# A change to a kernel

A Trainium2 kernel in raw Bass for eight cores. Each change is traced through the code before it is run; then its result is given, and at the end why.

## The inputs

From the reference program:

~~~python
D_MODEL = 1024
BATCH = 32
SEQ = 2048
DEPTH = 1
DEC_BATCH = 32
DEC_SEQ = 32
PAST_LEN = 4096
CHUNK = 64
D_MIX = D_MODEL
D_LRU = D_MIX // 2
D_CONV = D_MIX - D_LRU
LRU_HEADS = 8
LRU_HEAD_DIM = D_LRU // LRU_HEADS
LRU_CONV_W = 4
LRU_C = 8.0
CM_KERNEL = 31
D_FF = ((8 * D_MODEL // 3 + 127) // 128) * 128
N_MOD = 9
EPS = 1e-6
ADA_SCALE = 0.02
kernel_name = "hybrid_rglru_conformer_stream_step"
def setup_inputs(seed: int = 0) -> dict:
    key = jax.random.key(seed)
    ks = jax.random.split(key, 40)
    def nrm(k, shape, scale):
        return jax.random.normal(k, shape, jnp.float32) * scale
    def gain(k, shape):
        return 1.0 + 0.1 * jax.random.normal(k, shape, jnp.float32)
    u = jax.random.uniform(ks[21], (DEPTH, D_LRU), jnp.float32, minval=0.9, maxval=0.999)
    a_base = u ** (1.0 / LRU_C)
    lru_lambda = jnp.log(a_base) - jnp.log1p(-a_base)
    return {
        "x_prompt": nrm(ks[0], (BATCH, SEQ, D_MODEL), 1.0),
        "x_sample": nrm(ks[1], (DEC_BATCH, DEC_SEQ, D_MODEL), 1.0),
        "state_lru_h": nrm(ks[2], (DEPTH, DEC_BATCH, D_LRU), 0.5),
        "state_lru_conv": nrm(ks[3], (DEPTH, DEC_BATCH, LRU_CONV_W - 1, D_LRU), 1.0),
        "state_cm_conv": nrm(ks[4], (DEPTH, DEC_BATCH, CM_KERNEL - 1, D_CONV), 1.0),
        "c_prompt": nrm(ks[5], (BATCH, D_MODEL), 1.0),
        "c_sample": nrm(ks[6], (DEC_BATCH, D_MODEL), 1.0),
        "w_ada": nrm(ks[7], (DEPTH, D_MODEL, N_MOD * D_MODEL), ADA_SCALE),
        "b_ada": nrm(ks[8], (DEPTH, N_MOD * D_MODEL), 0.01),
        "ffn1_g": gain(ks[9], (DEPTH, D_MODEL)),
        "ffn1_wg": nrm(ks[10], (DEPTH, D_MODEL, D_FF), D_MODEL ** -0.5),
        "ffn1_wu": nrm(ks[11], (DEPTH, D_MODEL, D_FF), D_MODEL ** -0.5),
        "ffn1_wd": nrm(ks[12], (DEPTH, D_FF, D_MODEL), D_FF ** -0.5),
        "mix_g": gain(ks[13], (DEPTH, D_MODEL)),
        "w_in": nrm(ks[14], (DEPTH, D_MODEL, 2 * D_LRU + 2 * D_CONV), D_MODEL ** -0.5),
        "lru_conv_w": nrm(ks[15], (DEPTH, LRU_CONV_W, D_LRU), LRU_CONV_W ** -0.5),
        "lru_conv_b": nrm(ks[16], (DEPTH, D_LRU), 0.01),
        "lru_wa": nrm(ks[17], (DEPTH, LRU_HEADS, LRU_HEAD_DIM, LRU_HEAD_DIM), LRU_HEAD_DIM ** -0.5),
        "lru_ba": nrm(ks[18], (DEPTH, D_LRU), 0.01),
        "lru_wx": nrm(ks[19], (DEPTH, LRU_HEADS, LRU_HEAD_DIM, LRU_HEAD_DIM), LRU_HEAD_DIM ** -0.5),
        "lru_bx": nrm(ks[20], (DEPTH, D_LRU), 0.01),
        "lru_lambda": lru_lambda,
        "cm_dw_w": nrm(ks[22], (DEPTH, CM_KERNEL, D_CONV), CM_KERNEL ** -0.5),
        "cm_dw_b": nrm(ks[23], (DEPTH, D_CONV), 0.01),
        "cm_ln_g": gain(ks[24], (DEPTH, D_CONV)),
        "cm_ln_b": nrm(ks[25], (DEPTH, D_CONV), 0.01),
        "out_g_lru": gain(ks[26], (DEPTH, D_LRU)),
        "out_g_conv": gain(ks[27], (DEPTH, D_CONV)),
        "w_out": nrm(ks[28], (DEPTH, D_MIX, D_MODEL), D_MIX ** -0.5),
        "ffn2_g": gain(ks[29], (DEPTH, D_MODEL)),
        "ffn2_wg": nrm(ks[30], (DEPTH, D_MODEL, D_FF), D_MODEL ** -0.5),
        "ffn2_wu": nrm(ks[31], (DEPTH, D_MODEL, D_FF), D_MODEL ** -0.5),
        "ffn2_wd": nrm(ks[32], (DEPTH, D_FF, D_MODEL), D_FF ** -0.5),
        "final_g": gain(ks[33], (D_MODEL,)),
    }
~~~

## The kernel

This version passes the check below. Parts that the changes do not touch are left out, as marked.

~~~python
import contextlib
import numpy as np
import concourse.bass as bass
import concourse.mybir as mybir
from concourse.bass_utils import run_bass_kernel_spmd
F32 = mybir.dt.float32
BF16 = mybir.dt.bfloat16
AF = mybir.ActivationFunctionType
ALU = mybir.AluOpType
NCORES = 8
D = 1024
DFF = 2816
NJ = DFF // 128
DL = 512
SEQ = 2048
DSEQ = 32
NPT = 4 * SEQ
NST = 4 * DSEQ
NTOK = NPT + NST
# ... lines 20 to 26 stand in the diff
        h.append(x)
        i = len(h) - 1
        while i and h[i] < h[(i - 1) >> 1]:
# ... lines 30 to 58 left out
        def f(*a, **kw):
            self.rec.append((name, a, kw))
            return _FakeIns()
        return f
def _esz(ap):
    return 2 if ap.dtype == BF16 else 4
def _free(ap):
    n = 1
    for d in ap.shape[1:]:
        n *= int(d)
    return n
class Bank:
    probe = None
# ... lines 72 to 81 left out
class Prog:
    ENGS = ('pe', 'act', 'dve', 'pool', 'sp')
    TBL = {AF.Sqrt: ('sqrt_and_others',), AF.Silu: ('silu_and_others',),
# ... lines 85 to 91 left out
        self.ops = []
# ... lines 93 to 96 left out
        self.coll = None
        self.free = {'m': [3, 4, 5], 's': [6]}
    def sb(self, name, shape, dt, off):
        return self.nc.alloc_sbuf_tensor_at(name, list(shape), dt, offset=self.base + off)
    def bytes_of(self, ap):
# ... lines 102 to 112 left out
        if rng is None:
            lo = ap.offset * es
            hi = lo + sum(abs(s) * (c - 1) for s, c in dims) * es + es
# ... lines 116 to 130 left out
        for x in starts:
            lo = rng[0] + (e0 + x) * es
            hi = lo + span * es
            toks.update(range(lo // gr, (hi - 1) // gr + 1))
        return [('s' if small else 'S', g) for g in toks], self.quad(p0, dims[0][1])
    def tokens(self, aps):
        d = {}
        for ap in aps:
            if ap.tensor.name not in self.untracked:
                toks, m = self.bytes_of(ap)
                for t in toks:
                    d[t] = d.get(t, 0) | m
        return d.items()
    @staticmethod
    def quad(p0, n):
        m = 0
        for q in range(p0 // 32, (p0 + n - 1) // 32 + 1):
            m |= 1 << q
        return m
    def add(self, eng, fn, grp=None, cost=None, lat=None, bat=None):
        if self.coll is not None:
            Bank.probe = set()
            fn(_FakeEng())
            for b in Bank.probe:
                b.uses += 1
            self.coll.append((eng, fn, dict(grp=grp, cost=cost, lat=lat, bat=bat), Bank.probe))
            Bank.probe = None
            return None
        fk = _FakeEng()
        fn(fk)
        idx = len(self.ops)
        outs, ins = [], []
        c = l = 0.0
        tbl = None
        dma = False
        for name, a, kw in fk.rec:
            o1, i1 = [], []
            for i, v in enumerate(a):
                if isinstance(v, bass.AP):
                    (o1 if i == 0 else i1).append(v)
            for k, v in kw.items():
                if isinstance(v, bass.AP):
                    (o1 if k in ('out', 'accum_out') else i1).append(v)
            if kw.get('accum_op') is not None:
                i1.extend(o1)
            dma = name.startswith('dma_start')
# ... lines 177 to 180 left out
            if name == 'activation':
                tbl = self.TBL.get(kw.get('func'), tbl)
        deps = set()
        ops = self.ops
# ... lines 185 to 191 left out
        for t, m in self.tokens(outs):
            e = self.track.setdefault(t, ([], []))
            for w, wm in e[0]:
                if wm & m:
                    deps.add(w)
            for r, rm in e[1]:
                if rm & m:
                    deps.add(r)
            outtok.append((e, m))
        for e, m in outtok:
            kr = [(r, rm & ~m) for r, rm in e[1] if rm & ~m]
            kw_ = [(w, wm & ~m) for w, wm in e[0] if wm & ~m]
            if grp is not None:
                kw_ += [(w, wm & m) for w, wm in e[0] if wm & m and ops[w]['grp'] == grp]
            e[0][:] = kw_ + [(idx, m)]
            e[1][:] = kr
        deps.discard(idx)
        if grp is not None:
            deps = {d for d in deps if ops[d]['grp'] != grp}
        ops.append(dict(eng=eng, fn=fn, deps=deps, dma=dma, grp=grp, cost=cost or c, lat=lat or l, tbl=tbl, bat=bat))
        return idx
    def fits_banks(self, entry):
        need = [b.pool for b in entry[3] if b.b is None]
        return all(need.count(x) <= len(self.free[x]) for x in need)
    def put(self, entry):
        eng, fn, kw, bs = entry
        for b in bs:
            if b.b is None:
                b.b = self.free[b.pool].pop(0)
        self.add(eng, fn, **kw)
        for b in bs:
            b.uses -= 1
            if not b.uses:
                self.free[b.pool].append(b.b)
    def cost(self, eng, name, a, kw, outs, ins):
        out = outs[0] if outs else None
# ... lines 228 to 265 stand in the diff
        n = len(ops)
        bats = {}
        for i, o in enumerate(ops):
            if o['bat'] is not None:
                bats.setdefault(o['bat'], []).append(i)
        for b in bats.values():
            for i in b[1:]:
                ops[b[0]]['deps'] |= {d for d in ops[i]['deps'] if d not in b}
        users = [[] for _ in range(n)]
        ndep = [0] * n
        for i, o in enumerate(ops):
            ndep[i] = len(o['deps'])
            for d in o['deps']:
                users[d].append(i)
# ... lines 280 to 287 left out
        dmafree = 0.0
# ... lines 289 to 296 left out
        while left:
# ... lines 298 to 322 left out
            if e == 'act' and lasttbl is not None:
                i = min(av)
                if not self.fits(ops[i], lasttbl) and st - rt[i] < 3000.0:
# ... lines 326 to 329 left out
                    elif soon:
# ... lines 331 to 334 left out
                        av.append(i)
# ... lines 336 to 339 left out
            o = ops[i]
            c = o['cost']
            if e == 'act' and not self.fits(o, lasttbl):
                c += 1300.0
                lasttbl = o['tbl'][0]
                o['load'] = lasttbl
            tfree[e] = st + c
            if o['dma']:
                xfer = o['lat'] - 2200.0
                dmafree = max(dmafree, st + c) + xfer
                fin = dmafree + 2200.0
            else:
                fin = st + c + o['lat']
            o['st'] = st
            self.order[e].append(i)
            self.gorder.append(i)
            done[i] = 1
            left -= 1
            for u in users[i]:
                if fin > rt[u]:
                    rt[u] = fin
# ... lines 361 to 368 left out
    def fits(o, tbl):
        return o['tbl'] is None or tbl in o['tbl']
    def emit(self, stack):
        nc = self.nc
        ops = self.ops
# ... lines 374 to 396 left out
        for i in self.gorder:
            o = ops[i]
            e = o['eng']
            kn = known[e]
            need = {}
            dneed = {}
            for d in o['deps']:
                p = ops[d]
                if p['dma']:
                    if dknown[e].get(p['sem'], 0) < p['val']:
                        if dneed.get(p['sem'], (0, 0))[0] < p['val']:
# ... lines 408 to 415 left out
            for s, (v, d) in dneed.items():
                dknown[e][s] = v
                o['waits'].append(d)
# ... lines 419 to 421 left out
            for f, d in sorted(need.items(), key=lambda x: -ops[x[1]]['st']):
# ... lines 423 to 426 left out
                o['waits'].append(d)
# ... lines 428 to 445 left out
        def run(en, eng):
            for i in self.order[en]:
                o = ops[i]
                for d in o['waits']:
                    p = ops[d]
                    if p['dma']:
                        eng.wait_ge(dsem[p['sem']], p['val'])
                    else:
                        eng.wait_ge(esem[p['eng']], p['val'])
                if o.get('load'):
                    eng.preload_act_table_set(o['load'])
                ins = o['fn'](eng)
                if o['dma']:
                    ins.then_inc(dsem[o['sem']], 16)
                elif o.get('used'):
                    ins.then_inc(esem[en], 1)
            if en == 'sp':
                for s, v in sorted(dcnt.items()):
                    eng.wait_ge(dsem[s], v)
# ... lines 465 to 477 left out
        def _(e):
            run('sp', e)
def build_program():
    nc = bass.Bass("TRN2", target_bir_lowering=False)
    S = Prog(nc)
    es = contextlib.ExitStack()
    def din(name, shape):
        a = nc.dram_tensor(name, list(shape), F32, kind="ExternalInput").ap()
        S.untracked.add(a.tensor.name)
        return a
    def dout(name, shape):
        a = nc.dram_tensor(name, list(shape), F32, kind="ExternalOutput").ap()
        S.untracked.add(a.tensor.name)
        return a
    def dint(name, shape, dt=F32):
# ... lines 493 to 504 stand in the diff
    wabd = din("wabd", [128, 2 * 4 * 128])
    dstkd = din("dstkd", [128, 16 * 8 * 32])
    cmhd = din("cmhd", [128, 4 * 120])
    lchd = din("lchd", [128, 4 * 16])
    yd = dout("yd", [128, 8 * NTOK])
    o_h = dout("o_h", [128, 4 * NSEQ])
    o_lc = dout("o_lc", [128, 4 * NSEQ * 3])
    o_cm = dout("o_cm", [128, 4 * NSEQ * 30])
    def segs_of(c0, n):
# ... lines 514 to 531 stand in the diff
        home.append((t, c0 - FT[t][0]))
    x1d = [dint("x1_%d" % t, [128, 8 * n]) for t, (c0, n) in enumerate(FT)]
    hmd = [dint("hm_%d" % t, [128, 8 * n], BF16) for t, (c0, n) in enumerate(FT)]
    wguB = dint("wguB", [NJ, 128, 2 * 8 * 128], BF16)
    wddB = dint("wddB", [8, 128, NJ * 128], BF16)
    winB = dint("winB", [16, 128, 8 * 128], BF16)
    woutB = dint("woutB", [128, 8 * D], BF16)
    cud = [dint("cu_%d" % s, [128, 4, 31 + (SEQ if s < 4 else DSEQ)], BF16) for s in range(NSEQ)]
    PS = [es.enter_context(nc.psum_tensor("ps%d" % i, [128, 512], F32)) for i in range(8)]
    for i in range(8):
        S.banks[PS[i].name] = i
    so = [0]
    def small(name, shape, dt):
        n = int(np.prod(shape[1:])) * (2 if dt == BF16 else 4)
# ... lines 546 to 554 left out
    cT = small("cT", [128, 8, NSEQ], BF16)
# ... lines 556 to 563 left out
    S.add('sp', lambda e: e.dma_start(out=cTf[:], in_=cTd.rearrange("p (k s) -> p k s", k=8)))
    S.add('sp', lambda e: e.dma_start(out=badT[:], in_=badd))
    S.add('sp', lambda e: e.dma_start(out=g3T[:], in_=g3d.rearrange("p (k s) -> p k s", k=3)))
    S.add('sp', lambda e: e.dma_start(out=fgT[:], in_=fgd))
    S.add('dve', lambda e: e.memset(ones[:], 1.0))
    for i, v in enumerate((EPS, 1.0, -0.6931471805599453)):
        S.add('dve', lambda e, i=i, v=v: e.memset(epsc[:, i:i + 1], v))
    S.add('act', lambda e: e.activation(out=cT[:], in_=cTf[:], func=AF.Silu))
    W0 = SMALL
    class Lay:
        def __init__(self, off):
            self.off = off
        def __call__(self, name, shape, dt):
            n = int(np.prod(shape[1:])) * (2 if dt == BF16 else 4)
            o = self.off
            self.off += (n + 63) & ~63
            assert S.base + W0 + self.off <= nc.sbuf_usable_end, (name, self.off)
# ... lines 581 to 594 stand in the diff
        bias = badT[:, kk * 8:kk * 8 + 8].unsqueeze(2).to_broadcast([128, 8, 8])
        dst = (AB_B, AB_A, AB_G)[role][:, k3]
        S.add('dve', lambda e: e.tensor_tensor(out=dst, in0=src, in1=bias, op=ALU.add))
        if role == 1:
            S.add('dve', lambda e: e.scalar_tensor_tensor(
                out=dst, in0=dst, scalar=1.0, in1=g3T[:, k3, :].unsqueeze(2).to_broadcast([128, 8, 8]), op0=ALU.add, op1=ALU.mult))
        elif role == 2 and k3 != 1:
            S.add('dve', lambda e: e.tensor_scalar(out=dst, in0=dst, scalar1=0.5, scalar2=None, op0=ALU.mult))
    bid = [0]
    def rstd(out, ps, n):
        bid[0] += 1
        b = bid[0]
        S.add('act', lambda e: e.activation(out=out, in_=ps() if callable(ps) else ps, func=AF.Ln, scale=1.0 / n, bias=epsc[:, 0:1]), bat=b)
        S.add('act', lambda e: e.activation(out=out, in_=out, func=AF.Exp, scale=-0.5), bat=b)
    def hprime(out, x, rs, k3, k, segs):
        for (s, o, n, _) in segs:
# ... lines 611 to 616 left out
    def resid(x, ps, k3, k, segs):
        for (s, o, n, _) in segs:
            S.add('dve', lambda e, s=s, o=o, n=n: e.scalar_tensor_tensor(
                out=x[:, o:o + n], in0=(ps() if callable(ps) else ps)[:, o:o + n], scalar=AB_G[:, k3, k, s:s + 1], in1=x[:, o:o + n],
                op0=ALU.mult, op1=ALU.add))
    def mmg(out, pairs, start=True, stop=True):
        def f(e):
            o = out() if callable(out) else out
            for i, (l, r) in enumerate(pairs):
                x = e.matmul(o, lhsT=l, rhs=r, start=start and i == 0, stop=stop and i == len(pairs) - 1)
            return x
        S.add('pe', f)
    LA = Lay(0)
    Wgu = LA("Wgu", [128, NJ, 2, 8, 128], BF16)
    Wd = LA("Wd", [128, 8, NJ, 128], BF16)
    ACT0 = LA.off
    hT1 = LA("hT1", [128, 8, NT], BF16)
    aT1 = LA("aT1", [128, NJ, NT], BF16)
    XA = [LA("XA%d" % i, [128, 8, NT], F32) for i in range(2)]
    sg1 = [LA("sgA%d" % i, [128, NT], BF16) for i in range(2)]
# ... lines 637 to 644 stand in the diff
    CMZ = S.sb("CMZ", [128, 4, 31], BF16, stg + 1920 + 1024)
    def loadx(t):
        c0, n = FT[t]
        S.add('sp', lambda e: e.dma_start(out=XA[t % 2][:, :, 0:n], in_=kn(xd[:, 8 * c0:8 * (c0 + n)], n)))
    def sumsq(x, k, n, bank, sq):
        q = sq[k % len(sq)]
        S.add('act', lambda e: e.activation(out=q[:, 0:n], in_=x, func=AF.Square))
        mmg(PS[bank][:, 0:n], [(ones[:], q[:, 0:n])], k == 0, k == 7)
    def stats1(t):
        n = FT[t][1]
        for k in range(8):
            sumsq(XA[t % 2][:, k, 0:n], k, n, 6, sq1)
        rstd(rs1[:, 0:n], PS[6][:, 0:n], D)
    def hp1(t):
        for k in range(8):
            hprime(hT1[:, k], XA[t % 2][:, k], rs1, 0, k, segs_of(*FT[t]))
    def hm1(t):
        n = FT[t][1]
        rstd(rs1[:, 0:n], PS[7][:, 0:n], D)
        for k in range(8):
# ... lines 665 to 673 stand in the diff
    S.add('pool', lambda e: e.memset(CMZ[:], 0.0))
    S.add('pool', lambda e: e.memset(CMB[:], 0.0))
# ... lines 676 to 678 left out
    for s in range(4):
        S.add('sp', lambda e, s=s: e.dma_start(out=cud[s][:, :, 0:31], in_=CMZ[:]))
        S.add('sp', lambda e, s=s: e.dma_start(out=cud[4 + s][:, :, 0:31], in_=CMB[:, :, s, :]))
    for a in range(2):
        S.add('dve', lambda e, a=a: e.tensor_scalar(out=der[:, :, a], in0=V5T[:, :, 5 + a], scalar1=0.5, scalar2=None, op0=ALU.mult))
    S.add('act', lambda e: e.activation(out=der[:, :, 2], in_=V5T[:, :, 7], func=AF.Exp, scale=-1.0), bat='d')
    S.add('act', lambda e: e.activation(out=der[:, :, 2], in_=der[:, :, 2], func=AF.Ln, bias=epsc[:, 1:2]), bat='d')
    S.add('dve', lambda e: e.tensor_scalar(out=der[:, :, 3], in0=der[:, :, 2], scalar1=-4.0, scalar2=None, op0=ALU.mult))
# ... lines 687 to 706 stand in the diff
    ps1 = [0, 1, 2, 3, 4]
    def bank1():
        nb[0] += 1
        return PS[ps1[nb[0] % 5]]
    for t in range(NF):
        c0, nt = FT[t]
        X = XA[t % 2]
        for kk in kinds.get(t, ()):
            mod_kind(kk, slab1, 5)
        for j in range(NJ):
            if j == 2 and t > 0:
                hm1(t - 1)
            if j == 3 and t + 1 < NF:
                loadx(t + 1)
            if j == 12 and t + 1 < NF:
                stats1(t + 1)
            if t >= 2 and j % 6 == 5 and casts:
                o, i = casts.pop()
                S.add('pool', lambda e, o=o, i=i: e.dma_start(out=o, in_=i))
            pg, pu = bank1(), bank1()
            mmg(pg[:, 0:nt], [(Wgu[:, j, 0, k, :], hT1[:, k, 0:nt]) for k in range(8)])
            mmg(pu[:, 0:nt], [(Wgu[:, j, 1, k, :], hT1[:, k, 0:nt]) for k in range(8)])
            sj = sg1[j % 2]
            S.add('act', lambda e, pg=pg, sj=sj, nt=nt: e.activation(out=sj[:, 0:nt], in_=pg[:, 0:nt], func=AF.Silu))
            S.add('dve', lambda e, j=j, pu=pu, sj=sj, nt=nt: e.tensor_tensor(
# ... lines 732 to 739 stand in the diff
            sumsq(X[:, m, 0:nt], m, nt, 7, sq1)
            if m % 4 == 3:
# ... lines 742 to 747 stand in the diff
    Wab = LB("Wab", [128, 2, 4, 128], BF16)
    Dst = LB("Dst", [128, 16, 8, 32], BF16)
# ... lines 750 to 755 left out
    TI = LB("TI", [128, 4, MN], F32)
    GL = LB("GL", [128, 4, MN], F32)
# ... lines 758 to 764 stand in the diff
    vq = LB("vq", [128, 4, MN], BF16)
    RS = [LB("RS%d" % i, [128, MN], F32) for i in range(3)]
# ... lines 767 to 769 left out
    Wout = LB("Wout", [128, 8, D], BF16)
# ... lines 771 to 774 left out
    aT2 = LB("aT2", [128, NJ, NT], BF16)
    X2 = [LB("X2_%d" % i, [128, 8, NT], F32) for i in range(2)]
# ... lines 777 to 780 left out
    for m in (0, 2, 12 // 2 * 2, 8, 4, 6, 14, 10):
        S.add('sp', lambda e, m=m: e.dma_start(out=Win[:, m:m + 2], in_=winB[m:m + 2].rearrange("m p (k n) -> p m k n", k=8)))
        if m == 0:
            S.add('pool', lambda e: e.dma_start(out=Wab[:], in_=wabd.rearrange("p (a c n) -> p a c n", a=2, c=4)))
            S.add('pool', lambda e: e.dma_start(out=Dst[:], in_=dstkd.rearrange("p (g m n) -> p g m n", g=16, m=8)))
    for h in range(2):
        S.add('sp', lambda e, h=h: e.dma_start(out=Wout[:, 4 * h:4 * h + 4, :], in_=kn(woutB[:, h * 4096:(h + 1) * 4096], D)))
# ... lines 788 to 793 stand in the diff
    def bankf():
        nf[0] += 1
        return PS[nf[0] % 3]
    def pair(p, nt):
        return p[:].rearrange("p (c n) -> p c n", c=2)[:, :, 0:nt]
    def mixer(i):
        c0, nt = MIX[i]
        t, off = home[i]
        fn = FT[t][1]
        segs = segs_of(c0, nt)
        lx = LX[i % 2]
        lxp = LX[(i - 1) % 2]
        lo = []
        w = 0
        for (s, o, n, b) in segs:
            lo.append(w)
            w += 3 + n
        pl = MIX[i - 1][1] if i else 0
        P = S.coll = []
        S.add('sp', lambda e: e.dma_start(out=hTm[:, :, 0:nt], in_=kn(hmd[t], fn)[:, :, off:off + nt]))
        S.add('sp', lambda e: e.dma_start(out=X2[t % 2][:, :, off:off + nt], in_=kn(x1d[t], fn)[:, :, off:off + nt]))
        for (s, o, n, b), w in zip(segs, lo):
            if s >= 4:
                S.add('pool', lambda e, w=w, q=s - 4: e.tensor_copy(out=lx[:, :, w:w + 3], in_=LCH[:, :, 3 * q:3 * q + 3]))
            elif b == 0:
                S.add('pool', lambda e, w=w: e.memset(lx[:, :, w:w + 3], 0.0))
            else:
                S.add('pool', lambda e, w=w: e.tensor_copy(out=lx[:, :, w:w + 3], in_=lxp[:, :, pl:pl + 3]))
        def ends(s, o, n, b):
            return s >= 4 or b + n == SEQ
        def zmm(p, m, col):
            mmg(lambda: p[:, col:col + nt], [(Win[:, m, k, :], hTm[:, k, 0:nt]) for k in range(8)])
        L = S.coll = []
        for h in range(2):
# ... lines 828 to 830 left out
            for (s, o, n, b), w in zip(segs, lo):
# ... lines 832 to 857 left out
        for c in range(4):
            S.add('act', lambda e, c=c: e.activation(out=TI[:, c, 0:nt], in_=TR[:, c, 0:nt], func=AF.Exp,
                                                     scale=der[:, c, 2:3], bias=der[:, c, 2:3]), bat=bt)
        for c in range(4):
            S.add('act', lambda e, c=c: e.activation(out=TR[:, c, 0:nt], in_=TR[:, c, 0:nt], func=AF.Exp,
                                                     scale=der[:, c, 3:4], bias=der[:, c, 3:4]), bat=bt)
        S.add('act', lambda e: e.activation(out=TI[:, :, 0:nt], in_=TI[:, :, 0:nt], func=AF.Ln, scale=-0.99999988,
                                            bias=epsc[:, 1:2]), bat=bt)
        S.add('act', lambda e: e.activation(out=TI[:, :, 0:nt], in_=TI[:, :, 0:nt], func=AF.Exp, scale=0.5,
                                            bias=epsc[:, 2:3]), bat=bt)
# ... lines 868 to 896 left out
        for h in range(2):
# ... lines 898 to 902 left out
            S.add('act', lambda e, pa=pa: e.activation(out=tC[:, :, 0:nt], in_=pair(pa, nt), func=AF.Tanh, scale=0.5))
            S.add('dve', lambda e, h=h, pv=pv: e.scalar_tensor_tensor(
                out=U[:, 2 * h:2 * h + 2, 0:nt], in0=tC[:, :, 0:nt], scalar=1.0, in1=pair(pv, nt), op0=ALU.add, op1=ALU.mult))
            for (s, o, n, b) in segs:
                S.add('sp', lambda e, h=h, s=s, o=o, n=n, b=b: e.dma_start(
                    out=cud[s][:, 2 * h:2 * h + 2, 31 + b:31 + b + n], in_=U[:, 2 * h:2 * h + 2, o:o + n]))
                if ends(s, o, n, b):
# ... lines 910 to 912 left out
                    S.add('dve', lambda e, h=h, s=s: e.tensor_scalar(
                        out=CMO[s % 2][:, 2 * h:2 * h + 2, :], in0=CMO[s % 2][:, 2 * h:2 * h + 2, :], scalar1=0.5, scalar2=None, op0=ALU.mult))
# ... lines 915 to 942 stand in the diff
        mmg(lambda: z2[:, 0:nt], [(ones[:], vb[:, c, 0:nt]) for c in range(4)])
        mmg(lambda: z2[:, 256:256 + nt], [(ones[:], vq[:, c, 0:nt]) for c in range(4)])
        S.add('act', lambda e: e.activation(out=RS[1][:, 0:nt], in_=z2[:, 0:nt], func=AF.Copy, scale=1.0 / DL))
# ... lines 946 to 951 left out
        S.add('pool', lambda e: e.tensor_tensor(out=V[:, :, 0:nt], in0=V[:, :, 0:nt], in1=bc(RS[1]), op=ALU.subtract))
        S.add('dve', lambda e: e.tensor_tensor(out=V[:, :, 0:nt], in0=V[:, :, 0:nt], in1=bc(RS[2]), op=ALU.mult))
        for c in range(4):
            S.add('act', lambda e, c=c: e.activation(out=V[:, c, 0:nt], in_=V[:, c, 0:nt], func=AF.Silu, scale=vs(c, 40), bias=vs(c, 41)))
        S.add('act', lambda e: e.activation(out=vq[:, :, 0:nt], in_=V[:, :, 0:nt], func=AF.Square))
        z3 = Bank('s')
        mmg(lambda: z3[:, 0:nt], [(ones[:], vq[:, c, 0:nt]) for c in range(4)])
        rstd(RS[1][:, 0:nt], lambda: z3[:, 0:nt], DL)
        for c in range(4):
            S.add('dve', lambda e, c=c: e.scalar_tensor_tensor(
                out=MT[:, 4 + c, 0:nt], in0=V[:, c, 0:nt], scalar=vs(c, 43), in1=RS[1][:, 0:nt], op0=ALU.mult, op1=ALU.mult))
        E = S.coll = []
        X = X2[t % 2]
        z4 = Bank('s')
        for h in range(4):
            p = bankm()
            for m in (2 * h, 2 * h + 1):
                mmg(lambda p=p, m=m: p[:, 256 * (m % 2):256 * (m % 2) + nt],
                    [(Wout[:, k, m * 128:(m + 1) * 128], MT[:, k, 0:nt]) for k in range(8)])
            for m in (2 * h, 2 * h + 1):
                resid(X[:, m, off:off + nt], lambda p=p, m=m: p[:, 256 * (m % 2):256 * (m % 2) + nt], 1, m, segs)
            q = sq2[h % 2]
            q2 = q[:].rearrange("p (c n) -> p c n", c=2)[:, :, 0:nt]
            S.add('act', lambda e, h=h, q2=q2: e.activation(out=q2, in_=X[:, 2 * h:2 * h + 2, off:off + nt], func=AF.Square))
            mmg(lambda: z4[:, 0:nt], [(ones[:], q2[:, 0, :]), (ones[:], q2[:, 1, :])], h == 0, h == 3)
        rstd(rsX[:, off:off + nt], lambda: z4[:, 0:nt], D)
        S.coll = None
        return P, L, C, E
    def merge(F, ms, fm):
        tot = sum(len(x) for m in ms for x in m)
        iF = iM = 0
        for P, L, C, E in ms:
            for x in P:
                S.put(x)
                iM += 1
            il = ic = ie = 0
            while il < len(L) or ic < len(C) or ie < len(E):
                while iF < len(F) and iF * tot < iM * len(F) * fm:
                    S.put(F[iF])
                    iF += 1
                if il == len(L) and ic == len(C):
                    x = E[ie]
                    ie += 1
                else:
                    l = ic == len(C) or (il < len(L) and il * len(C) <= ic * len(L))
                    if not S.fits_banks(L[il] if l else C[ic]):
                        l = not l
                    if l:
                        x = L[il]
                        il += 1
                    else:
                        x = C[ic]
                        ic += 1
                S.put(x)
                iM += 1
        for x in F[iF:]:
            S.put(x)
    def hp2(t):
        S.coll = r = []
        for k in range(8):
            hprime(hT2[:, k], X2[t % 2][:, k], rsX, 2, k, segs_of(*FT[t]))
        S.coll = None
# ... lines 1014 to 1016 left out
    def ffn2(t):
        c0, nt = FT[t]
        segs = segs_of(c0, nt)
        X = X2[t % 2]
        S.coll = r = []
# ... lines 1022 to 1034 left out
        for m in range(8):
            p = bankf()
            for h in range(2):
                w = rdn[nd[0] % NDN]
                nd[0] += 1
                S.add('sp', lambda e, m=m, h=h, w=w: e.dma_start(out=w[:], in_=kn(wddB[m][:, h * 1408:(h + 1) * 1408], 128)))
                mmg(p[:, 0:nt], [(w[:, j, :], aT2[:, 11 * h + j, 0:nt]) for j in range(11)], h == 0, h == 1)
            resid(X[:, m], p, 2, m, segs)
            sumsq(X[:, m, 0:nt], m, nt, 7, sq2)
        rstd(rsY[:, 0:nt], PS[7][:, 0:nt], D)
        for m in range(8):
            S.add('dve', lambda e, m=m: e.scalar_tensor_tensor(
                out=X[:, m, 0:nt], in0=X[:, m, 0:nt], scalar=fgT[:, m:m + 1], in1=rsY[:, 0:nt], op0=ALU.mult, op1=ALU.mult))
            if m % 4 == 3:
                S.add('sp', lambda e, m=m: e.dma_start(out=kn(yd[:, 8 * c0:8 * (c0 + nt)], nt)[:, m - 3:m + 1, :],
                                                       in_=X[:, m - 3:m + 1, 0:nt]))
# ... lines 1051 to 1057 stand in the diff
        if t + 1 < NF:
            merge(hp2(t + 1), [], 1.0)
    S.add('sp', lambda e: e.dma_start(out=o_h, in_=LHO[:].rearrange("p c v -> p (c v)")))
# ... lines 1061 to 1075 stand in the diff
    v5 = np.concatenate([
        f(inp['lru_conv_w'])[0], f(inp['lru_conv_b']), f(inp['lru_ba']), f(inp['lru_bx']), f(inp['lru_lambda']),
        f(inp['cm_dw_w'])[0], f(inp['cm_dw_b']), f(inp['cm_ln_g']), f(inp['cm_ln_b']),
        f(inp['out_g_lru']), f(inp['out_g_conv'])], axis=0)
    assert v5.shape == (44, DL)
    wab = np.zeros((128, 2, 4, 128), np.float32)
    for a, w in enumerate((f(inp['lru_wa'])[0], f(inp['lru_wx'])[0])):
# ... lines 1083 to 1085 left out
    dst = np.zeros((4, 32, 16, 8, 32), np.float32)
    dw = f(inp['cm_dw_w'])[0]
    for r in range(4):
        for m in range(8):
            if 4 * m + r >= 1:
                for ch in range(32):
# ... lines 1092 to 1098 stand in the diff
        wgu1=gu(inp['ffn1_wg'], inp['ffn1_wu']), wgu2=gu(inp['ffn2_wg'], inp['ffn2_wu']),
        wdd1=down(inp['ffn1_wd']), wdd2=down(inp['ffn2_wd']),
        wind=np.ascontiguousarray(f(inp['w_in'])[0].reshape(8, 128, 16, 128).transpose(2, 1, 0, 3)).reshape(16, 128, 1024),
        woutd=np.ascontiguousarray(f(inp['w_out'])[0].reshape(8, 128, D).transpose(1, 0, 2)).reshape(128, 8 * D),
        v5d=chan(v5), wabd=wab.reshape(128, 1024), dstkd=dst.reshape(128, 16 * 8 * 32),
    )
    xp = f(inp['x_prompt'])
    xs = f(inp['x_sample'])
    sh = f(inp['state_lru_h'])[0]
    slc = f(inp['state_lru_conv'])[0]
    scm = f(inp['state_cm_conv'])[0]
    cp = f(inp['c_prompt'])
    cs = f(inp['c_sample'])
    maps = []
# ... lines 1113 to 1119 stand in the diff
        cv = np.concatenate([cp[s], cs[s]], axis=0)
        m['cTd'] = np.ascontiguousarray(cv.reshape(NSEQ, 8, 128).transpose(2, 1, 0)).reshape(128, 64)
        maps.append(m)
    return maps
def kernel(**inputs):
# ... lines 1125 to 1128 left out
    def back(r, name, n):
        return r[name].reshape(128, 4, NSEQ, n).transpose(2, 3, 1, 0).reshape(NSEQ, n, DL)
    ys = []
# ... lines 1132 to 1139 stand in the diff
    outs = []
    for s in (slice(0, 4), slice(4, 8)):
        outs += [np.ascontiguousarray(np.concatenate([a[s] for a in x], axis=0))[None] for x in (h, lc, cm)]
    return (y_p, y_s, *outs)
~~~

## The check

Each version is built for the chip and then run in the instruction-level simulator with its race detector on. The run must end, and the outputs must be finite and agree with the reference within bounds. A version can fail by a data race, a semaphore race, a deadlock, NaN or inf, wrong values, a read of memory that it has not written, or a refusal by the build. The simulator fills memory that was never written with NaN and refuses most reads of bytes that still belong to an earlier tile.

## Change 1, to the kernel above

~~~diff
--- before.py
+++ after.py
@@ -20,7 +20,11 @@
 NSEQ = 8
 EPS = 1e-6
 NT = 512
+COLS = ([(0, 0, SEQ)] + [(4 + q, SEQ + DSEQ * q, SEQ + DSEQ * (q + 1)) for q in range(4)]
+        + [(i, NST + SEQ * i, NST + SEQ * (i + 1)) for i in range(1, 4)])
 SMALL = 4480
+def _tiles():
+    return ([(512 * i, 512) for i in range(3)] + [(1536, 384), (1920, 256)] + [(2176 + 512 * i, 512) for i in range(12)])
 class Heap:
     @staticmethod
     def push(h, x):
@@ -228,38 +232,37 @@
         n = _free(out) if out is not None else 1
         if name.startswith('dma_start'):
             nb = n * int(out.shape[0]) * max(_esz(out), _esz(ins[0]))
-            return (80.0 if eng == 'sp' else 700.0), 2200.0 + nb / (200.0 if eng == 'sp' else 330.0)
+            return (80.0 if eng == 'sp' else 700.0), 2200.0 + nb / (220.0 if eng == 'sp' else 300.0)
         if eng == 'pe':
-            rhs = kw.get('rhs') if name == 'matmul' else kw.get('identity')
+            rhs = kw.get('rhs')
             nn = _free(rhs)
-            lhs = kw.get('lhsT') if name == 'matmul' else kw.get('in_')
-            m = _free(lhs)
-            c = max(nn / 2.33 + 2.5, 80.0)
-            if rhs.dtype == F32:
-                c *= 4
-            if name == 'matmul' and m <= 32 and int(lhs.shape[0]) == 128 and nn > 64:
+            lhs = kw.get('lhsT')
+            c = max(nn / 2.37 + 2.5, 60.0)
+            if int(_free(lhs)) <= 32 and nn > 64:
                 c = c / 3.3
-            return c, 230.0
+            return c, 240.0
         ps = any(x.tensor.name in self.banks for x in ins)
+        ptr = sum(1 for x in ins if _free(x) == 1 and n > 1)
         if eng == 'act':
-            ptr = sum(1 for k in ('scale', 'bias') if isinstance(kw.get(k), bass.AP))
-            return (55.0 if ps else 95.0) + 0.835 * n + (190.0 if kw.get('accum_out') is not None else 0.0) + 60.0 * ptr, 180.0
+            return (165.0 if ps else 208.0) + 0.8125 * n + 90.0 * ptr, 200.0
         if eng == 'dve':
             two = sum(1 for x in ins if _free(x) > 1) >= 2
-            if name == 'reciprocal':
-                return 70.0 + 6.4 * n, 130.0
             if name == 'tensor_tensor_scan':
-                return 90.0 + 2.5 * n, 130.0
-            if name in ('tensor_tensor', 'scalar_tensor_tensor') or ps:
-                return 70.0 + (1.05 if ps else 1.25) * n, 130.0
+                return 440.0 + 1.9 * n, 170.0
+            if name in ('tensor_tensor', 'scalar_tensor_tensor'):
+                if all(_esz(x) == 2 for x in ins + outs if _free(x) > 1) and not ps:
+                    return 100.0 + 0.55 * n, 170.0
+                return (150.0 if ps else 215.0) + (1.04 if n <= 512 else 1.3) * n, 170.0
+            if name == 'memset':
+                return 100.0 + 0.5 * n, 170.0
             bf = all(_esz(x) == 2 for x in ins + outs if _free(x) > 1)
-            return 80.0 + n * (0.30 if bf else 0.6), 130.0
+            return 170.0 + n * (0.34 if bf else 0.6 if not ptr else 0.9), 170.0
         if eng == 'pool':
             if name == 'tensor_tensor':
-                return 120.0 + 2.4 * n, 130.0
+                return 120.0 + 2.4 * n, 200.0
             if name == 'memset':
-                return 100.0 + 1.0 * n, 130.0
-            return 150.0 + 3.4 * n, 130.0
+                return 100.0 + 1.0 * n, 200.0
+            return 550.0 + 1.0 * n, 200.0
         return 60.0, 0.0
     def schedule(self):
         ops = self.ops
@@ -493,12 +496,13 @@
         return nc.dram_tensor(name, list(shape), dt, kind="Internal").ap()
     xd = din("xd", [128, 8 * NTOK])
     cTd = din("cTd", [128, 64])
-    wad = din("wad", [9, 8, 128, 8 * 128])
+    wad = din("wad", [7, 8, 128, 8 * 128])
+    wad0 = din("wad0", [2, 2, 128, 8 * 512])
     badd = din("badd", [128, 72])
     g3d = din("g3d", [128, 24])
     fgd = din("fgd", [128, 8])
-    wgu = [din("wgu%d" % i, [NJ, 128, 2 * 8 * 128]) for i in (1, 2)]
-    wdd = [din("wdd%d" % i, [8, 128, NJ * 128]) for i in (1, 2)]
+    wgu = [din("wgu%d" % i, [NJ // 2, 128, 2 * 2 * 8 * 128]) for i in (1, 2)]
+    wdd = [din("wdd%d" % i, [4, 128, 2 * NJ * 128]) for i in (1, 2)]
     wind = din("wind", [16, 128, 8 * 128])
     woutd = din("woutd", [128, 8 * D])
     v5d = din("v5d", [128, 4 * 44])
@@ -514,18 +518,16 @@
         r = []
         c = c0
         while c < c0 + n:
-            if c < NPT:
-                s, e, b = c // SEQ, (c // SEQ + 1) * SEQ, c // SEQ * SEQ
-            else:
-                q = (c - NPT) // DSEQ
-                s, e, b = 4 + q, NPT + (q + 1) * DSEQ, NPT + q * DSEQ
-            e = min(e, c0 + n)
-            r.append((s, c - c0, e - c, c - b))
+            s, lo, hi = next(x for x in COLS if x[1] <= c < x[2])
+            e = min(hi, c0 + n)
+            r.append((s, c - c0, e - c, c - lo))
             c = e
         return r
-    FT = [(512 * i, 512) for i in range(15)] + [(7680, 384), (8064, 256)]
+    FT = _tiles()
     NF = len(FT)
-    MIX = [(256 * i, 256) for i in range(31)] + [(7936, 128), (8064, 256)]
+    MIX = []
+    for c0, n in FT:
+        MIX += [(c0 + i, min(256, n - i)) for i in range(0, n, 256)]
     home = []
     for c0, n in MIX:
         t = next(i for i, (a, m) in enumerate(FT) if a <= c0 < a + m)
@@ -581,14 +583,18 @@
             return S.sb(name, shape, dt, W0 + o)
     def kn(ap, n):
         return ap.rearrange("p (k n) -> p k n", n=n)
-    def mod_kind(kk, slab, bank):
+    def mod_kind(kk, slab, bank, W=128):
         k3, role = kk // 3, kk % 3
-        for ch in range(8):
-            sl = slab[ch % len(slab)]
-            S.add('pool', lambda e, ch=ch, sl=sl: e.dma_start(out=sl[:], in_=kn(wad[kk, ch], 128)))
-            def mm(e, ch=ch, sl=sl):
-                for k in range(8):
-                    r = e.matmul(PS[bank][:, ch * 8:ch * 8 + 8], lhsT=sl[:, k, :], rhs=cT[:, k, :], start=(k == 0), stop=(k == 7))
+        for i in range(D // W):
+            sl = slab[i % len(slab)]
+            S.add('pool', lambda e, i=i, sl=sl: e.dma_start(out=sl[:], in_=kn(wad0[kk, i] if kk < 2 else wad[kk - 2, i], W)),
+                  lat=None if kk < 2 else 20000.0)
+            def mm(e, i=i, sl=sl):
+                for c in range(W // 128):
+                    ch = i * (W // 128) + c
+                    for k in range(8):
+                        r = e.matmul(PS[bank][:, ch * 8:ch * 8 + 8], lhsT=sl[:, k, c * 128:(c + 1) * 128], rhs=cT[:, k, :],
+                                     start=(k == 0), stop=(k == 7))
                 return r
             S.add('pe', mm)
         src = PS[bank][:, 0:64].rearrange("p (k s) -> p k s", s=8)
@@ -637,8 +643,9 @@
     sq1 = [LA("sqA%d" % i, [128, NT], BF16) for i in range(3)]
     rs1 = LA("rsA", [128, NT], F32)
     slab1 = [LA("slab", [128, 8, 128], BF16)]
-    slab0 = [S.sb("slabA%d" % i, [128, 8, 128], BF16, W0 + ACT0 + 8192 + 22528 + 16384 + i * 2048) for i in range(8)]
-    slab2 = [S.sb("slabB%d" % i, [128, 8, 128], BF16, W0 + ACT0 + 8192 + i * 2048) for i in range(8)]
+    slab0 = [S.sb("slabA%d" % i, [128, 8, 512], BF16, W0 + 90112 + i * 8192) for i in range(2)]
+    slab2 = [S.sb("slabB%d" % i, [128, 8, 512], BF16, W0 + 90112 + 16384 + i * 8192) for i in range(2)]
+    slabC = [S.sb("slabC%d" % i, [128, 8, 128], BF16, W0 + ACT0 + 8192 + 22528 + 16384 + i * 2048) for i in range(8)]
     stg = W0 + ACT0 + 8192 + 16384
     CMH = S.sb("CMH", [128, 4, 120], F32, stg)
     CMB = S.sb("CMB", [128, 4, 4, 31], BF16, stg + 1920)
@@ -665,9 +672,9 @@
             st = sq1[k % 3]
             hprime(st, XA[t % 2][:, k], rs1, 1, k, segs_of(*FT[t]))
             S.add('sp', lambda e, k=k, st=st: e.dma_start(out=kn(hmd[t], n)[:, k, :], in_=st[:, 0:n]))
+    mod_kind(1, slab0, 5, 512)
     loadx(0)
-    mod_kind(1, slab0, 5)
-    mod_kind(0, slab2, 4)
+    mod_kind(0, slab2, 4, 512)
     S.add('sp', lambda e: e.dma_start(out=V5T[:], in_=v5d.rearrange("p (c v) -> p c v", c=4)))
     S.add('sp', lambda e: e.dma_start(out=LCH[:], in_=lchd.rearrange("p (c v) -> p c v", c=4)))
     S.add('sp', lambda e: e.dma_start(out=CMH[:], in_=cmhd.rearrange("p (c v) -> p c v", c=4)))
@@ -687,20 +694,26 @@
     S.add('dve', lambda e: e.tensor_scalar(out=der[:, :, 2], in0=der[:, :, 2], scalar1=-8.0, scalar2=None, op0=ALU.mult))
     stats1(0)
     hp1(0)
-    for j in range(NJ):
-        S.add('pool', lambda e, j=j: e.dma_start(out=Wgu[:, j], in_=wgu[0][j].rearrange("p (u k n) -> p u k n", u=2, k=8)))
-    mod_kind(2, slab1, 5)
-    for m in range(8):
-        S.add('pool', lambda e, m=m: e.dma_start(out=Wd[:, m], in_=kn(wdd[0][m], 128)))
+    def wguload(g):
+        S.add('pool', lambda e: e.dma_start(out=Wgu[:, 2 * g:2 * g + 2],
+                                            in_=wgu[0][g].rearrange("p (j u k n) -> p j u k n", j=2, u=2, k=8)))
+    for g in range(9):
+        wguload(g)
+    mod_kind(2, slabC, 5)
+    for g in range(9, 11):
+        wguload(g)
+    for m in range(4):
+        S.add('pool', lambda e, m=m: e.dma_start(out=Wd[:, 2 * m:2 * m + 2],
+                                                 in_=wdd[0][m].rearrange("p (m j n) -> p m j n", m=2, j=NJ)))
     casts = []
     for m in range(8):
-        casts.append((winB[2 * m:2 * m + 2], wind[2 * m:2 * m + 2]))
+        casts.append((winB[2 * m:2 * m + 2].rearrange("m p x -> (m p) x"), wind[2 * m:2 * m + 2].rearrange("m p x -> (m p) x")))
     for h in range(2):
         casts.append((woutB[:, h * 4096:(h + 1) * 4096], woutd[:, h * 4096:(h + 1) * 4096]))
     for j in range(NJ):
-        casts.append((wguB[j], wgu[1][j]))
+        casts.append((wguB[j], wgu[1][j // 2][:, (j % 2) * 2048:(j % 2 + 1) * 2048]))
     for m in range(8):
-        casts.append((wddB[m], wdd[1][m]))
+        casts.append((wddB[m], wdd[1][m // 2][:, (m % 2) * NJ * 128:(m % 2 + 1) * NJ * 128]))
     casts.reverse()
     kinds = {1: (4, 3), 2: (5,), 4: (7,), 6: (6,), 8: (8,)}
     nb = [0]
@@ -732,8 +745,10 @@
                 out=aT1[:, j, 0:nt], in0=pu[:, 0:nt], in1=sj[:, 0:nt], op=ALU.mult))
         if t + 1 < NF:
             hp1(t + 1)
+        else:
+            tail = S.coll = []
         for m in range(8):
-            p = bank1()
+            p = bank1() if t + 1 < NF else PS[m % 3]
             mmg(p[:, 0:nt], [(Wd[:, m, j, :], aT1[:, j, 0:nt]) for j in range(11)], True, False)
             mmg(p[:, 0:nt], [(Wd[:, m, j, :], aT1[:, j, 0:nt]) for j in range(11, NJ)], False, True)
             resid(X[:, m], p, 0, m, segs_of(c0, nt))
@@ -742,6 +757,7 @@
                 S.add('sp', lambda e, m=m, X=X, nt=nt, t=t: e.dma_start(
                     out=kn(x1d[t], nt)[:, m - 3:m + 1, :], in_=X[:, m - 3:m + 1, 0:nt]))
     hm1(NF - 1)
+    S.coll = None
     assert not casts, len(casts)
     LB = Lay(0)
     Win = LB("Win", [128, 16, 8, 128], BF16)
@@ -758,7 +774,6 @@
     U = LB("U", [128, 4, MN], BF16)
     tC = LB("tC", [128, 2, MN], F32)
     stk = [LB("stk%d" % i, [128, 4, MN + 28], BF16) for i in range(2)]
-    stkL = [S.sb("stkL%d" % i, [128, 4, 396], BF16, W0 + i * 4096) for i in range(2)]
     V = LB("V", [128, 4, MN], F32)
     assert LB.off <= 90112, LB.off
     vb = LB("vb", [128, 4, MN], BF16)
@@ -788,6 +803,7 @@
     def vs(c, i):
         return V5T[:, c, i:i + 1]
     nf = [0]
+    kc = [0]
     Bank.tensors = PS
     def bankm():
         return Bank('m')
@@ -915,28 +931,29 @@
                     S.add('sp', lambda e, h=h, s=s: e.dma_start(
                         out=o_cm.rearrange("p (c v) -> p c v", c=4)[:, 2 * h:2 * h + 2, 30 * s:30 * s + 30],
                         in_=CMO[s % 2][:, 2 * h:2 * h + 2, :]))
-        cw = [o + 28 * j for j, (s, o, n, b) in enumerate(segs)]
-        tot = cw[-1] + segs[-1][2]
         for c in range(4):
-            sk = (stk if len(segs) == 1 else stkL)[c % 2]
-            for r in range(4):
-                for (s, o, n, b), w in zip(segs, cw):
-                    S.add('sp', lambda e, c=c, r=r, s=s, n=n, b=b, w=w, sk=sk: e.dma_start(
-                        out=sk[32 * r:32 * r + 32, :, w:w + n + 28],
-                        in_=cud[s].rearrange("(q h) c l -> h q c l", q=4)[:, :, c, b + r:b + r + n + 28]), grp=('k', i, c))
             if len(segs) > 1 or c % 2 == 0:
                 p = bankm()
-            col = 256 * (c % 2) if len(segs) == 1 else 0
-            def conv(e, c=c, p=p, col=col, sk=sk):
-                for m in range(8):
-                    for q in range(4):
-                        x = e.matmul(p[32 * q:32 * q + 32, col:col + tot], lhsT=Dst[:, 4 * c + q, m, :],
-                                     rhs=sk[:, q, 4 * m:4 * m + tot], start=(m == 0), stop=(m == 7))
-                return x
-            S.add('pe', conv)
-            for (s, o, n, b), w in zip(segs, cw):
-                S.add('act', lambda e, c=c, p=p, col=col, o=o, n=n, w=w: e.activation(
-                    out=V[:, c, o:o + n], in_=p[:, col + w:col + w + n], func=AF.Identity, scale=0.5, bias=vs(c, 39)))
+            for gi, (sg, col) in enumerate([(segs, 256 * (c % 2))] if len(segs) == 1 else [(segs[:1], 0), (segs[1:], 256)]):
+                sk = stk[kc[0] % 2]
+                kc[0] += 1
+                cw = [o - sg[0][1] + 28 * j for j, (s, o, n, b) in enumerate(sg)]
+                tot = cw[-1] + sg[-1][2]
+                for r in range(4):
+                    for (s, o, n, b), w in zip(sg, cw):
+                        S.add('sp', lambda e, c=c, r=r, s=s, n=n, b=b, w=w, sk=sk: e.dma_start(
+                            out=sk[32 * r:32 * r + 32, :, w:w + n + 28],
+                            in_=cud[s].rearrange("(q h) c l -> h q c l", q=4)[:, :, c, b + r:b + r + n + 28]), grp=('k', i, c, gi))
+                def conv(e, c=c, p=p, col=col, sk=sk, tot=tot):
+                    for m in range(8):
+                        for q in range(4):
+                            x = e.matmul(p[32 * q:32 * q + 32, col:col + tot], lhsT=Dst[:, 4 * c + q, m, :],
+                                         rhs=sk[:, q, 4 * m:4 * m + tot], start=(m == 0), stop=(m == 7))
+                    return x
+                S.add('pe', conv)
+                for (s, o, n, b), w in zip(sg, cw):
+                    S.add('act', lambda e, c=c, p=p, col=col, o=o, n=n, w=w: e.activation(
+                        out=V[:, c, o:o + n], in_=p[:, col + w:col + w + n], func=AF.Identity, scale=0.5, bias=vs(c, 39)))
         S.add('dve', lambda e: e.tensor_copy(out=vb[:, :, 0:nt], in_=V[:, :, 0:nt]))
         S.add('act', lambda e: e.activation(out=vq[:, :, 0:nt], in_=V[:, :, 0:nt], func=AF.Square))
         z2 = Bank('s')
@@ -1051,7 +1068,7 @@
         S.coll = None
         return r
     mixes = [[i for i in range(len(MIX)) if home[i][0] == t] for t in range(NF)]
-    merge([], [mixer(i) for i in mixes[0]], 1.0)
+    merge(tail, [mixer(i) for i in mixes[0]], 3.0)
     merge(hp2(0), [], 1.0)
     for t in range(NF):
         merge(ffn2(t), [mixer(i) for i in mixes[t + 1]] if t + 1 < NF else [], 0.9)
@@ -1061,15 +1078,14 @@
     S.emit(es)
     es.close()
     return nc
-def _tiles():
-    return [(512 * i, 512) for i in range(15)] + [(7680, 384), (8064, 256)]
 def _prep_inputs(inp):
     f = lambda a: np.ascontiguousarray(np.asarray(a, dtype=np.float32))
     def gu(g, u):
         a = np.stack([f(g)[0].reshape(8, 128, NJ, 128), f(u)[0].reshape(8, 128, NJ, 128)])
-        return np.ascontiguousarray(a.transpose(3, 2, 0, 1, 4)).reshape(NJ, 128, 2048)
+        return np.ascontiguousarray(
+            a.reshape(2, 8, 128, NJ // 2, 2, 128).transpose(3, 2, 4, 0, 1, 5)).reshape(NJ // 2, 128, 4096)
     def down(w):
-        return np.ascontiguousarray(f(w)[0].reshape(NJ, 128, 8, 128).transpose(2, 1, 0, 3)).reshape(8, 128, NJ * 128)
+        return np.ascontiguousarray(f(w)[0].reshape(NJ, 128, 4, 2, 128).transpose(2, 1, 3, 0, 4)).reshape(4, 128, 2 * NJ * 128)
     def chan(a):
         r = a.shape[0]
         return np.ascontiguousarray(a.reshape(r, 4, 128).transpose(2, 1, 0)).reshape(128, 4 * r)
@@ -1092,7 +1108,8 @@
                     dst[r, ch, :, m, ch] = dw[4 * m + r - 1].reshape(16, 32)[:, ch]
     g3 = np.concatenate([f(inp['ffn1_g']), f(inp['mix_g']), f(inp['ffn2_g'])], axis=0)
     shared = dict(
-        wad=np.ascontiguousarray(f(inp['w_ada'])[0].reshape(8, 128, 9, 8, 128).transpose(2, 3, 1, 0, 4)).reshape(9, 8, 128, 1024),
+        wad=np.ascontiguousarray(f(inp['w_ada'])[0][:, 2 * D:].reshape(8, 128, 7, 8, 128).transpose(2, 3, 1, 0, 4)).reshape(7, 8, 128, 1024),
+        wad0=np.ascontiguousarray(f(inp['w_ada'])[0][:, :2 * D].reshape(8, 128, 2, 2, 512).transpose(2, 3, 1, 0, 4)).reshape(2, 2, 128, 4096),
         badd=np.ascontiguousarray(f(inp['b_ada'])[0].reshape(72, 128).T),
         g3d=np.ascontiguousarray(g3.reshape(3, 8, 128).transpose(2, 0, 1)).reshape(128, 24),
         fgd=np.ascontiguousarray(f(inp['final_g']).reshape(8, 128).T),
@@ -1113,7 +1130,7 @@
     for c in range(NCORES):
         s = slice(4 * c, 4 * c + 4)
         m = dict(shared)
-        x = np.concatenate([xp[s].reshape(NPT, D), xs[s].reshape(NST, D)], axis=0)
+        x = np.concatenate([xp[4 * c], xs[s].reshape(NST, D), xp[4 * c + 1:4 * c + 4].reshape(3 * SEQ, D)], axis=0)
         m['xd'] = np.concatenate([x[a:a + n].reshape(n, 8, 128).transpose(2, 1, 0).reshape(128, 8 * n) for a, n in _tiles()], axis=1)
         m['cmhd'] = chan(scm[s].reshape(120, DL))
         m['lchd'] = chan(np.concatenate([slc[s].reshape(12, DL), sh[s]], axis=0))
@@ -1132,8 +1149,8 @@
     for r in R:
         ys.append(np.concatenate([r['yd'][:, 8 * a:8 * (a + n)].reshape(128, 8, n).transpose(2, 1, 0).reshape(n, D)
                                   for a, n in _tiles()], axis=0))
-    y_p = np.concatenate([y[:NPT].reshape(4, SEQ, D) for y in ys], axis=0)
-    y_s = np.concatenate([y[NPT:].reshape(4, DSEQ, D) for y in ys], axis=0)
+    y_p = np.concatenate([np.concatenate([y[:SEQ], y[SEQ + NST:]], axis=0).reshape(4, SEQ, D) for y in ys], axis=0)
+    y_s = np.concatenate([y[SEQ:SEQ + NST].reshape(4, DSEQ, D) for y in ys], axis=0)
     h = [back(r, 'o_h', 1)[:, 0] for r in R]
     lc = [back(r, 'o_lc', 3) for r in R]
     cm = [back(r, 'o_cm', 30) for r in R]
~~~

### Trace

1. Hunks, in order.
- `COLS`, `_tiles`: column order becomes sequence 0, four decode sequences, sequences 1 to 3. There are 17 tiles, and the last has 512 columns.
- `cost`: new scheduling estimates.
- `wad`, `wad0`, `wgu`, `wdd`: new DRAM shapes.
- `segs_of`, `FT`, `MIX`: follow the new order.
- `mod_kind(W)`, `slab0`, `slab2`, `slabC`: slabs at byte 90112 and over `XA[1]`; banks 5 and 4.
- Startup: `wguload` pairs, four `Wd` loads, cast sources.
- Last tile: down-projection collected in `tail`, banks `PS[m % 3]`; `hm1(NF - 1)` too.
- `stkL` removed; conv groups use `stk` by `kc`.
- `merge(tail, ..., 3.0)`.
- Host packing and unpacking.

2. Does the column order agree on both sides? Tiles are 0, 512, 1024 (512 each), 1536 (384), 1920 (256), then 2176 to 7808 (512 each), ending at 8320 = `NTOK`. The host concatenates `xp[4c]`, the decode rows and three prompts. `y[:SEQ]`, `y[SEQ:SEQ + NST]` and `y[SEQ + NST:]` invert that. `segs_of(1920, 256)` gives (0,0,128,1920), (4,128,32,0), (5,160,32,0), (6,192,32,0), (7,224,32,0). These are consistent.

3. Weight packing. `gu` yields (pair, p, j, u, k, n), 4096 elements, which `wguload` unpacks as "(j u k n)". The cast takes `(j % 2) * 2048`, one j, correct. `down` yields (m pair, p, m, j, n); the cast stride is NJ*128 = 2816, correct. `wad0` gives per kind two chunks of (k, 512), and `sl[:, k, c*128:(c+1)*128]` with `ch = 4i + c` covers 0 to 7. `wad[kk - 2]` matches the host slice from `2 * D`.

4. Slab placement. `slab0` and `slab2` occupy 90112 to 122880, inside `Wd`. Byte tokens make the later `Wd` load depend on the slab matmuls. `slabC` is at 135168+8192+22528+16384 = 182272, which is `XA[1]`, eight slabs of 2048 ending at 198656. `loadx(1)` is added later, so the tracker orders it.

5. Casts: 8+2+22+8 = 40. Tiles 2 to 16 issue at j = 5, 11, 17, giving 45 chances. The `assert not casts` holds.

6. Conv for the mixed tile. Group 0: tot = 128, width 156. Group 1: o relative 0, 32, 64, 96 gives w = 0, 60, 120, 180, tot = 212, written width 240, within `MN + 28` = 284. Reads reach 28+212 = 240, all written. Bank columns are 256 to 468. Group 1's start clears the bits of the bank but not the data (Trainium skill, PSUM page), and group 0's sums are already complete. This place holds.

7. The collected tail. While `S.coll` is a list, `add` appends and does not record an op or its tokens. For t = 16 the deferred ops read `Wd`, `aT1`, `X = XA[0]`, and use `sq1` and `rs1`. Then `S.coll = None` and the code continues with direct `S.add` calls: the `Win` loads, `Wab`, `Dst`, and both `Wout` halves. These enter the program before every tail op. Does any of them touch live bytes?

8. LA map in bytes. `Wgu` 0 to 90112. `Wd` 90112 to 135168. `hT1` to 143360. `aT1` to 165888. `XA[0]` to 182272. `XA[1]` to 198656. `sg1` to 200704, `sq1` to 203776, `rs1` to 205824, slab to 207872. `Wgu` and `hT1` are dead in the tail; `Wd`, `aT1` and `XA[0]` are live.

9. LB map. `Win` through `V` lie below 90112 by the assert, so `Win`, `Wab` and `Dst` are over dead `Wgu`. After `V`: `vb` 2048, `vq` 2048, `RS` 3072. If these begin near 90112, `Wout` begins near 97280 plus the omitted lines. `Wout` takes 16384, `aT2` 22528, `X2` 32768. The exact starts depend on omitted lines 767 to 769 and 771 to 774, so bounds are needed.

10. Upper bound. The SBUF page leaves about 208 KiB (212992) usable; minus SMALL 4480 that is 208512. Hence `X2_0` starts at or below 208512-32768 = 175744, and `Wout`, with the following `aT2`, at or below 153216-16384 = 136832. If `V` ends well below 90112, `Wout` could start somewhat lower. `Wout` between about 97000 and 135168 lies over `Wd`; between 135168 and 136832 it reaches past 143360 into `aT1`. Every such position hits a live buffer.

11. What does the tracker do with this? `Wout`'s DMA is added with the tile-16 down matmuls still unrecorded. Of `Wd`'s readers it waits only for the earlier ones. When the tail matmul is put later, it gains a dependency on the `Wout` DMA and so reads `Wout` weights as `Wd`. This is ordered, so there is no race, but the data is wrong. Both buffers are bf16, so this part alone is finite.

12. `X2_0`. `merge` runs `for x in P: S.put(x)` before the first `F` entry. P of mixer 0 holds `e.dma_start(out=X2[t % 2][:, :, off:off + nt], ...)` with t = 0, off = 0. With a consecutive layout that begins near 90112, as in step 9, `X2_0` starts at or above about 97280+16384+22528 = 136192 and at or below 175744. Its end is at least 152576, above 143360, and its start is below 182272. So it lands on `aT1`, `XA[0]` or both. `X2` is followed by more omitted buffers for ffn2, which pull the start down, most likely onto `aT1`.

13. Consequence on `aT1`: fp32 words of `x1d[0]` are read as pairs of bf16. The low halves have arbitrary exponent fields; about one in 256 is all ones, which is NaN or inf, and many others are huge. The first matmul over them spreads this into PSUM, `resid`, `x1d[16]`, `hmd[16]` and then `yd`. If `X2_0` lay only on `XA[0]`, values would be finite and wrong.

14. Does fm = 3.0 rescue the rest? F ends at a third of the total, about two thirds of mixer 0. It changes only the order after P and has no effect on the direct `Wout` loads.

15. Banks: the tail uses 0 to 2 and 7; the pools are 3 to 5 and 6. These are disjoint. The tracker adds edges by put order, so no cycle appears from the tail. Lambda captures such as `p`, `m=m`, `X=X`, `t=t` are bound.

16. Weighing. The certain fault is that deferred last-tile ops read buffers already overwritten by `Wout` and `X2_0`. It is ordered, so races and deadlock are unlikely. The first visible sign should be NaN or inf from fp32 halves read as bf16; finite wrong values are the alternative if the omitted layout places `X2_0` over `XA[0]` alone. The forecast is NaN or inf.

Verdict before the run: it produces NaN or inf (chance of passing: 10 in 100).

### Result

The version read memory that it had not written, or went out of bounds.

~~~text
RuntimeError: Attempt to read data for sbuf tensor XA0_61 (id: 24) accessed memory that's potentially conflicting with
  - X2_0_122 (line 104, 
~~~

## Trying a fix

Step 12: `XA0_61` is the last tile's `X`, read by the deferred `resid`; `X2_0_122` is mixer 0's `X2[0]`, whose load `merge` records first. The rest is cut. The tail must be recorded before that load and, for step 11, before `Wout`'s.

~~~diff
--- before.py
+++ after.py
@@ -799,4 +799,6 @@
             S.add('pool', lambda e: e.dma_start(out=Wab[:], in_=wabd.rearrange("p (a c n) -> p a c n", a=2, c=4)))
             S.add('pool', lambda e: e.dma_start(out=Dst[:], in_=dstkd.rearrange("p (g m n) -> p g m n", g=16, m=8)))
+    for x in tail:
+        S.put(x)
     for h in range(2):
         S.add('sp', lambda e, h=h: e.dma_start(out=Wout[:, 4 * h:4 * h + 4, :], in_=kn(woutB[:, h * 4096:(h + 1) * 4096], D)))
@@ -1069,5 +1071,5 @@
         return r
     mixes = [[i for i in range(len(MIX)) if home[i][0] == t] for t in range(NF)]
-    merge(tail, [mixer(i) for i in mixes[0]], 3.0)
+    merge([], [mixer(i) for i in mixes[0]], 1.0)
     merge(hp2(0), [], 1.0)
     for t in range(NF):
~~~

Only `Win`, `Wab` and `Dst`, ending at byte 43008 inside dead `Wgu`, are now recorded before the tail. `Wout`, `X2[0]` and every other mixer write over bytes that the tail reads get their edges from its reads. Banks 0 to 2 stay apart from the mixer's pools, so the scheduler may still overlap the two. The patch adds no space. The main risk is a fault hidden so far in the mixed tile's conv groups or in left-out lines that rest on column order. Chance of passing: 83 in 100.

The patched version passed the check.

The pass confirms the order cure; the patched version was not run on a chip. Putting the tail before `Wout` and mixer 0 gives up the interleaving of `merge(tail, ..., 3.0)` in recording; later reordering is left to the scheduler. "Only `Win`, `Wab` and `Dst`" goes beyond the printed code: lines 777 to 780 are left out. That `Wout` covers `Wd` also rests on left-out lines; no run put the tail after the `Wout` loads but before mixer 0, so the pass does not tell the two apart.

## Why change 1 failed

Dependencies follow put order: `add` gives a collected operation its tokens only when `put` records it. Before the change the last tile was added directly, ahead of every mixer load, so the tracker made those loads wait for it. A chip would be harmed: where the bytes overlap, `resid` would take `X2` data as part of tile 16's residual, correctly synchronised and wrong (inferred, not run).

The trace in hindsight. The forecast was wrong about how the failure shows, though the trace had the cause. Steps 7 and 12 decided it.

Step 16, "The first visible sign should be NaN or inf", is false: the simulator refused a read of bytes that another tile had taken. Step 13, "spreads this into PSUM" and "values would be finite and wrong", and step 16, "finite wrong values are the alternative", are false as simulator results for the same reason.

Step 12's "most likely onto `aT1`" was a guess from left-out layout lines. The first matmuls on `aT1` come before the first `resid`, yet the refused read was of `XA[0]`, so `X2_0` likely starts at or above 165888, within step 10's bound of 175744.

Step 11's `Wout` fault is not shown by the message, and the printed lines do not fix where `Wout` lies, so step 16's "certain" goes too far for it. The patched version records those loads after the tail in any case. Its words "this part alone is finite" are false as a simulator result, since a read of `Wd` bytes that `Wout` had taken would be refused.

To carry over. When operations are collected for later while a tracker orders by put order, list every buffer they still read or write and check each access to those bytes that used to come after them and is now added directly or put ahead of them. If one is a write through another tile to bytes that they still read, forecast the checker's refusal of the overlaid read before reasoning about values.
